# A change to a kernel

A Trainium2 kernel in raw Bass. Each change is traced through the code before it is run; then its result is given, and at the end why.

## The inputs

From the reference program:

~~~python
D_MODEL = 1024
BATCH = 1
SEQ = 512
DEPTH = 1
MEM_LEN = 256
ROPE_THETA = 500000.0
EPS = 1e-6
NEG = -1e30
Q_BLOCK = 128
N_BRANCH = 3
BRANCH_WIDTH = 512
A_HEADS = 8
A_HEAD_DIM = 64
A_ROT = A_HEAD_DIM // 4
IDX_HEADS = 8
IDX_DIM = 64
IDX_ROT = IDX_DIM // 4
TOPK_MAX = 256
B_HEADS = 8
B_NOPE = 64
B_ROPE = 32
B_VDIM = 64
B_QK = B_NOPE + B_ROPE
B_Q_RANK = 384
B_KV_RANK = 256
M_HEADS = 4
M_HEAD_DIM = 128
SPLITS = (
    A_HEADS * A_HEAD_DIM,
    A_HEADS * A_HEAD_DIM,
    A_HEADS * A_HEAD_DIM,
    IDX_HEADS * IDX_DIM,
    IDX_DIM,
    IDX_HEADS,
    BRANCH_WIDTH,
    B_Q_RANK,
    B_KV_RANK,
    B_ROPE,
    BRANCH_WIDTH,
    M_HEADS * M_HEAD_DIM,
    BRANCH_WIDTH,
    N_BRANCH * D_MODEL,
)
D_IN = (4 * A_HEADS * A_HEAD_DIM + IDX_DIM + IDX_HEADS + BRANCH_WIDTH
        + B_Q_RANK + B_KV_RANK + B_ROPE + BRANCH_WIDTH
        + M_HEADS * M_HEAD_DIM + BRANCH_WIDTH + N_BRANCH * D_MODEL)
POOL_WINDOWS = (2, 4, 8, 16)
N_HEADS = 16
def setup_inputs(seed=0):
    out = dict(first_inputs(seed))
    for name, value in second_inputs(seed + 1).items():
        if name != "x":
            out[name + "_2"] = value
    return out
def setup_inputs(seed=0):
    import zlib
    import numpy as np
    out = dict(_drawn_inputs(seed))
    spreads = {}
    factors = {'g_norm': 8.0,
     'g_qn_a': 8.0,
     'g_kn_a': 8.0,
     'g_cq': 8.0,
     'g_ckv': 8.0,
     'g_qn_b': 8.0,
     'g_kn_b': 8.0,
     'g_mem': 8.0,
     'g_qn_m': 8.0,
     'g_kn_m': 8.0,
     'pe_k_2': 64.0,
     'pe_v_2': 30.28,
     'norm_mix_2': 8.0,
     'w_in_2': 5.917,
     'w_pool_2': 6.052,
     'pool_scale_2': 8.0,
     'w_ck1_2': 8.0,
     'w_ck2_2': 8.0,
     'w_cv1_2': 8.0,
     'w_cv2_2': 8.0,
     'w_proj_pool_2': 6.054,
     'w_proj_nsa_2': 8.0,
     'w_out_2': 5.795,
     'norm_mlp_2': 64.0,
     'w_ff1_2': 8.0,
     'w_ff2_2': 8.0}
    for name, (base, spread) in spreads.items():
        noise = np.random.default_rng([zlib.crc32(name.encode()), seed]).standard_normal(out[name].shape)
        drawn = base * np.exp(spread * noise) if base else spread * noise
        out[name] = __import__('jax').numpy.asarray(drawn.astype(out[name].dtype))
    for name, factor in factors.items():
        out[name] = (out[name] * factor).astype(out[name].dtype)
    return out
~~~

## The kernel

This version passes the check below. Parts that the changes do not touch are left out, as marked.

~~~python
from contextlib import ExitStack
import itertools
import numpy as np
import concourse.bass as bass
from concourse import mybir
ALU = mybir.AluOpType
ACT = mybir.ActivationFunctionType
AX = mybir.AxisListType
F32 = mybir.dt.float32
F32R = mybir.dt.float32r
I32 = mybir.dt.int32
P = 128
S = 512
TT = S // P
D = 1024
KT = D // P
# ... lines 17 to 27 left out
GATED, MERGED, XRES = 512, 1536, 3816
# ... lines 29 to 54 left out
IN1_FEATURES = (5, 7, 9)
IN1_TWICE = 1
# ... lines 57 to 63 stand in the diff
ITEMS = (1, 6, 7, 5, 4, 2, 3)
ITEMS_D, ITEMS_P = (6, 1, 7, 5, 4), (2, 3)
# ... lines 66 to 120 left out
def strips_emptied(who, through):
    return sum(who == g for g in STRIPS[:through + 1])
def at(i, count):
    if isinstance(i, int):
        return count(i)
    step = count(2) - count(1)
    return i * step + (count(1) - step)
def wait(eng, sem, value):
    if not isinstance(value, int) or value > 0:
        eng.wait_ge(sem, value)
# ... lines 131 to 164 left out
def two_block_kernel(
# ... lines 166 to 169 left out
    with ExitStack() as ctx:
# ... lines 171 to 174 left out
        def place(name, shape, dt=F32, where=None):
            n = int(np.prod(shape[1:]))
            if where is None:
                where = top[0]
                top[0] += -(-n // 8) * 8
                assert top[0] <= SIZE, (name, top[0])
            return nc.alloc_sbuf_tensor_at(name, shape, dt, offset=base + 4 * where)
        proj = place("proj", [P, TT, GATES])
        projr = place("projr", [P, TT, GATES], F32R, where=0)
        xt_hi = place("xt_hi", [P, KT, S], F32R)
        xt_lo = place("xt_lo", [P, KT, S], F32R)
# ... lines 186 to 189 left out
        E = top[0]
# ... lines 191 to 229 left out
        item_hi, item_lo = {}, {}
# ... lines 231 to 242 left out
        part_sums = [place(f"part_sum{k}", [P, 2, S], where=E - 4096 + 1024 * k) for k in range(3)]
# ... lines 244 to 277 left out
        for name, src, w in (("qb", g_qn_b[0:1, 64:96], 0), ("kb", g_kn_b[0:1, 64:96], 32),
                             ("qa", g_qn_a[0:1, 0:16], 64), ("ka", g_kn_a[0:1, 0:16], 80)):
# ... lines 280 to 286 stand in the diff
        wc2 = place("wc2", [P, 2, 2, 64], where=A + 320)
        hid_t = place("hid_t", [P, 2, P], where=A + 576)
# ... lines 289 to 294 left out
        r_cols = place("r_cols", [P, TT, P], where=top[0])
        r_rows = place("r_rows", [P, S], where=top[0])
        ang = place("ang", [P, 4, TT, 24])
        cos1 = place("cos1", [P, TT, 24])
        sin1 = place("sin1", [P, TT, 24])
# ... lines 300 to 305 stand in the diff
        half = place("half", [P, 8])
        m8 = place("m8", [P, 8])
# ... lines 308 to 319 left out
        queries2 = [queries, [projr[:, h // 2, XRES + S * (h % 2):XRES + S * (h % 2) + S] for h in range(HEADS)]]
        keys2 = [[[k_parts[:, kind, part, :] for part in range(2)] for kind in range(2)],
                 [[projr[:, 2 * kind + part, U2:U2 + S] for part in range(2)] for kind in range(2)]]
        index_keys = [ix_k[:, part, :] for part in range(2)]
        ys_a = (beside[:, :, 32:544], beside[:, :, 544:1056])
        x1_d = nc.dram_tensor("x1_d", (S, D), F32, kind="Internal").ap()
        bank = [ctx.enter_context(nc.psum_tensor(f"bank{i}", [P, 512], F32)) for i in range(8)]
        VEC = dict(norm=0, mem=8, qb=16, kb=17, qa=18, ka=19, qm=20, km=21,
                   mix=22, mlp=30, pool=38, cq=42, ckv=45, pek=47, pev=63)
        names = (
            "x_in", "x_in1", "x_in2", "x_rest", "norm_in", "gains_in", "ident_in", "mem_in", "cst_in", "late_in", "vec_in", "pos_in", "row_in", "xres_in", "spilled", "w1_in", "wc2_in", "w1v_in",
# ... lines 331 to 343 stand in the diff
        landed_lo = [ctx.enter_context(nc.semaphore(f"landed_lo{i}")) for i in range(RING)]
        landed = [ctx.enter_context(nc.semaphore(f"landed{i}")) for i in range(RING)]
        UNITS, PASSES = [], []
        STAGE_UNITS, STAGE_PASSES = {}, {}
        def add_pass(stage, units, **empty):
            STAGE_UNITS.setdefault(stage, [len(UNITS), 0])
            STAGE_PASSES.setdefault(stage, [len(PASSES), 0])
            for j, u in enumerate(units):
                UNITS.append(dict(dict(start=True, stop=True, gate=None, k_lo=None), **u,
# ... lines 353 to 390 left out
        def nsa_unit(g, pair, i, kind, odd):
            h = 2 * pair + odd
            u = dict(q=queries2[g][h][:, i * P:(i + 1) * P], scale=64 ** -0.5, stop=kind == 2,
# ... lines 394 to 400 stand in the diff
        for g in range(2):
            for pair in range(HEADS // 2):
                add_pass("n", [nsa_unit(g, pair, i, kind, odd)
                               for kind in (1, 2) for i in LARGE_SMALL for odd in range(2)],
# ... lines 405 to 519 left out
            sp.wait_ge(sem["half_set"], 1)
# ... lines 521 to 584 left out
                        sp.wait_ge(sem["emptied_d"], strips_emptied("D", STRIP_OUT1 - 3))
# ... lines 586 to 601 left out
                        sp.wait_ge(sem["x_added"], 8)
# ... lines 603 to 624 left out
                        sp.wait_ge(sem["product_done"], f * 7 + (PRODUCTS.index(RAW_FREE[name]) - 6))
# ... lines 626 to 629 left out
            sp.wait_ge(sem["xt_hi"], 24)
            sp.wait_ge(sem["xt_lo"], 24)
# ... lines 632 to 649 left out
            pool.memset(vec_b[0:6, :], 1.0).then_inc(sem["half_set"], 1)
            pool.wait_ge(sem["half_set"], 1)
            pool.memset(half[:], -0.5).then_inc(sem["half_set"], 1)
            pool.wait_ge(sem["half_set"], 2)
            pows = [0]
            def inv_sqrt(n):
                pool.wait_ge(sem["stat_ready"], pows[0] + 1)
                pool.tensor_tensor(rstd[:, 0:n], stat[:, 0:n], half[:, 0:n], ALU.pow).then_inc(sem["pow_done"], 1)
# ... lines 658 to 700 left out
                pool.wait_ge(sem["stat_ready"], pows[0] + 1)
                pool.tensor_tensor(rstd_x[:, c:c + n], stat[:, first:first + n], half[:, 0:n], ALU.pow)\
                    .then_inc(sem["pow_done"], 1)
# ... lines 704 to 716 left out
                pool.wait_ge(sem["emptied_a"], strips_emptied("A", IN1_AT[IN1_FEATURES[n]]))
# ... lines 718 to 769 left out
                pool.wait_ge(sem["item_lo"], at(i, lambda j: 5 * t(j) + 5))
                for m in ITEMS_P:
                    pool.wait_ge(sem["item_hi"], at(i, lambda j: 7 * t(j) + ITEMS.index(m) + 1))
                    pool.tensor_tensor(item_lo[m][:], quarter[item_of[m]][:], item_hi[m][:].bitcast(F32), ALU.subtract)\
                        .then_inc(sem["item_lo_p"], 1)
# ... lines 775 to 784 left out
                pool.wait_ge(sem["stat_of"], t + 1)
                pool.tensor_tensor(rstd[:, t:t + 1], stat[:, t:t + 1], half[:, 0:1], ALU.pow).then_inc(sem["pow_of"], 1)
        @block.tensor
        def _(pe):
# ... lines 789 to 803 left out
            def transposes(pieces):
                def work(b):
                    o = 0
                    for src, k, m in pieces:
                        ins = pe.transpose(b[0:m, o:o + k], src, ident[0:k, 0:k])
                        o += k
                    return ins
                return work
# ... lines 812 to 824 left out
                    pe.wait_ge(sem["emptied_a" if who == "A" else "emptied_d"],
                               at(i, lambda j: strips_emptied(who, strip(j) - 2)))
# ... lines 827 to 885 left out
                    pe.wait_ge(sem["x_added"], 8 * (r - 1) + 4 * (k // 4) + 4)
                transposes([(proj[:, t, XRES + P * k:XRES + P * k + P], P, P) for t in range(TT)])(bank[k if r else k % 4])\
                    .then_inc(sem["x_turned"], 1)
# ... lines 889 to 928 left out
            def raw_parts(r):
                def before(kt):
# ... lines 931 to 934 left out
                    pe.wait_ge(sem["xt_hi"], ready)
                    pe.wait_ge(sem["xt_lo"], ready)
                    if r == 0 and kt in (2, 3):
# ... lines 938 to 946 stand in the diff
                o = bank[b][:, c:c + w["k"].shape[-1]]
                ins = pe.matmul(o, w["q"], w["k"], start=True, stop=w["k_lo"] is None)
                if w["k_lo"] is not None:
                    ins = pe.matmul(o, w["q"], w["k_lo"], start=False, stop=True)
# ... lines 951 to 973 left out
            def strip_left(n):
                pe.wait_ge(sem["emptied_a"], strips_emptied("A", n))
            def strip_scaled(n):
                pe.wait_ge(sem["emptied_d"], strips_emptied("D", n))
# ... lines 978 to 996 left out
                    pe.wait_ge(sem["r1_spread"], 1)
# ... lines 998 to 1049 left out
                    pe.wait_ge(sem["xt_hi"], k + 1)
                    term(xt_hi, w_hi, k, k == 0)
                    pe.wait_ge(sem["xt_lo"], k + 1)
# ... lines 1053 to 1178 left out
                        pe.wait_ge(sem["gate_half"], half_no)
# ... lines 1180 to 1182 left out
                    pe.wait_ge(sem["gate_half"], half_no)
# ... lines 1184 to 1206 left out
                    pe.wait_ge(sem["gate_half"], half_no + 1)
# ... lines 1208 to 1275 left out
                    pe.wait_ge(sem["emptied_a"], strips_emptied("A", STRIP_IN2 + 1))
# ... lines 1277 to 1281 left out
                    pe.wait_ge(sem["emptied_a"], strips_emptied("A", STRIP_IN2 + 2))
                    pe.wait_ge(sem["r_spread"], 1)
                    group("rb", 0, transposes([(r_cols[:, t, :], P, P) for t in range(TT)]))
            def hidden(b):
                for lp in range(16):
                    c = W1C + 256 * (lp % 4)
                    pe.matmul(b[0:64, 0:256], flat[0][:, lp, :], proj[:, lp // 4, c:c + 256], start=lp == 0, stop=lp == 15,
                              skip_group_check=True)
                    ins = pe.matmul(b[64:P, 0:256], flat[1][:, lp, :], w1v[:, lp, :], start=lp == 0, stop=lp == 15,
                                    skip_group_check=True)
                return ins
            def hidden_layers(kt):
                if kt == 3:
                    pe.wait_ge(sem["emptied_a"], strips_emptied("A", STRIP_IN2 + 3))
# ... lines 1296 to 1310 left out
                    pe.wait_ge(sem["emptied_a"], strips_emptied("A", STRIP_IN2 + 4))
# ... lines 1312 to 1347 left out
                    pe.wait_ge(sem["emptied_a"], strips_emptied("A", STRIP_IN2 + 5))
# ... lines 1349 to 1356 left out
                    pe.wait_ge(sem["emptied_d"], strips_emptied("D", STRIP_M2))
# ... lines 1358 to 1420 left out
            def last_strip(s, p0):
# ... lines 1422 to 1424 left out
                h_hi, h_lo = h_last
                for t in range(TT):
# ... lines 1427 to 1433 left out
                    ins.then_inc(sem["tile_done"], 1)
            def product(m, banks, first):
# ... lines 1436 to 1443 left out
                ins.then_inc(sem["product_done"], 1)
            def seven_products(i, parity, t):
                def taken(n):
                    pe.wait_ge(sem["product_added"], at(i, lambda j: 7 * t(j) + n))
                pe.wait_ge(sem["h_hi"], at(i, lambda j: 3 * t(j) + 3))
                pe.wait_ge(sem["h_lo"], at(i, lambda j: 3 * t(j) + 3))
                two, one, three = 4 * parity, 4 * parity + 2, 4 - 4 * parity
                for m in PRODUCTS:
                    n = ITEMS.index(m)
                    pe.wait_ge(sem["item_hi"], at(i, lambda j: 7 * t(j) + n + 1))
                    if m in ITEMS_P:
                        pe.wait_ge(sem["item_lo_p"], at(i, lambda j: 2 * t(j) + ITEMS_P.index(m) + 1))
                    else:
                        pe.wait_ge(sem["item_lo"], at(i, lambda j: 5 * t(j) + ITEMS_D.index(m) + 1))
# ... lines 1458 to 1463 left out
                    elif m == 7:
# ... lines 1465 to 1471 stand in the diff
                        product(4, two, False)
# ... lines 1473 to 1478 left out
            def ff_step(i, parity, t):
                if not isinstance(i, int):
                    pe.wait_ge(sem["product_added"], at(i, lambda j: 7 * t(j) - 1))
                ff_up(i, lambda j: STRIP_FF + 1 + t(j), lambda j: PAIR_FF + 4 + 4 * t(j))
# ... lines 1483 to 1489 stand in the diff
                ff_step(i, 0, lambda j: 2 * j)
            def last_rows(kt):
                if kt % 2 == 0:
                    pe.wait_ge(sem["h_hi"], 22 + kt // 2)
                    pe.wait_ge(sem["h_lo"], 22 + kt // 2)
            pe.wait_ge(sem["product_added"], 48)
            strip(0, lambda j: STRIP_LAST, lambda j: PAIR_LAST, 2, h_last, S, False, before=last_rows)
            pe.wait_ge(sem["product_added"], 49)
            last_strip(STRIP_LAST + 1, PAIR_LAST + 2)
        @block.scalar
        def _(act):
# ... lines 1501 to 1516 left out
            def strip_wait(i, s):
                act.wait_ge(sem["pair_used"], at(i, lambda j: strip_end(s(j))))
                sx = s(i if isinstance(i, int) else 1)
                return bank[strip_banks(sx)]
            def turned_hi(r, k, v, pair=None):
                act.wait_ge(sem["x_turned"], 8 * r + k + 1)
                if r:
                    act.wait_ge(sem["pair_used"], pair + 10)
                act.mul(xt_hi[:, k, :], bank[k if r else k % 4][:], vec[:, v + k:v + k + 1]).then_inc(sem["xt_hi"], 1)
            def row_squares(t, src, c, before):
                wait(act, sem["squares"], before)
                act.activation(junk[:, D:2 * D], src, ACT.Square, accum_out=stat[:, c:c + 1]).then_inc(sem["squares"], 1)
            def empty_in1(j):
                banks = strip_wait(0, lambda _: IN1_AT[j])
# ... lines 1531 to 1533 left out
                ins.then_inc(sem["emptied_a"], 1)
            def empty_mem(b):
                banks = strip_wait(0, lambda _: MEM_AT[b])
                for t in range(2):
                    ins = act.mul(kvm[:, t, S * b:S * b + S], banks[t][:], rstd_x[:, 4 + t:5 + t])
                ins.then_inc(sem["emptied_a"], 1)
            def gate1_tanh(s, g):
                act.wait_ge(sem["emptied_d"], strips_emptied("D", s))
                act.activation(g, g, ACT.Tanh, scale=0.5).then_inc(sem["gate1_tanh"], 1)
# ... lines 1543 to 1550 left out
                act.activation(parts[2 * k][0:64], b[0:64, :], ACT.Copy).then_inc(sem["first_half_hi"], 1)
# ... lines 1552 to 1570 left out
            def gate_tanh(n, c):
# ... lines 1572 to 1580 left out
                ins.then_inc(sem["sq_made"], 1)
            def rank_squares():
                act.wait_ge(sem["emptied_a"], strips_emptied("A", IN1_AT[6]))
# ... lines 1584 to 1586 left out
                                       accum_out=stat2[:, 8 + 4 * n + t:9 + 4 * n + t]).then_inc(sem["cq_squares"], 1)
            def roots(k, src, n):
                act.wait_ge(sem["mean_made"], k + 1)
                act.activation(rstd[:, 0:n], src[:, 0:n], ACT.Sqrt).then_inc(sem["root_made"], 1)
# ... lines 1591 to 1613 left out
            act.wait_ge(sem["sin_in"], 1)
            act.activation(sin1[:], ang[:, 1], ACT.Sin).then_inc(sem["sin_out"], 1)
            act.activation(cos1[:], ang[:, 1], ACT.Sin, scale=0.5).then_inc(sem["sin_out"], 1)
            in1_hi(6)
            act.wait_ge(sem["pow_done"], 1)
# ... lines 1619 to 1631 left out
            act.wait_ge(sem["pow_done"], 2)
# ... lines 1633 to 1666 left out
            act.wait_ge(sem["emptied_a"], strips_emptied("A", MEM_AT[0]))
            act.wait_ge(sem["ix_acc"], 24)
            act.activation(sq_km[:], kvm[:, :, 0:S], ACT.Square).then_inc(sem["sq_made"], 1)
# ... lines 1670 to 1673 left out
            act.wait_ge(sem["emptied_a"], strips_emptied("A", IN1_AT[4]))
# ... lines 1675 to 1692 left out
            act.wait_ge(sem["cq_squares"], 8)
            empty_in1(8)
            act.wait_ge(sem["emptied_a"], strips_emptied("A", IN1_AT[8]))
            act.activation(sq_m[:], proj[:, :, QM:QM + S], ACT.Square).then_inc(sem["sq_made"], 1)
# ... lines 1697 to 1793 left out
                ins.then_inc(sem["emptied_a"], 1)
                act.wait_ge(sem["emptied_a"], strips_emptied("A", STRIP_UQ + 2 * b))
                act.activation(sq_q[:], proj[:, :, QB + 384 * b:QB + 384 * b + 384], ACT.Square).then_inc(sem["b_squares"], 1)
# ... lines 1797 to 1800 left out
                ins.then_inc(sem["emptied_a"], 1)
                act.wait_ge(sem["emptied_a"], strips_emptied("A", STRIP_UKV + 2 * b))
                act.activation(sq_k[:].rearrange("p t (h d) -> p t h d", h=4),
                               proj[:, :, KVB + S * b:KVB + S * b + S].rearrange("p t (h d) -> p t h d", h=4)[:, :, :, 0:64],
                               ACT.Square).then_inc(sem["b_squares"], 1)
# ... lines 1806 to 1838 left out
                    act.wait_ge(sem["emptied_d"], strips_emptied("D", STRIP_MERGE + 3))
# ... lines 1840 to 1896 left out
            def squares(n, b, scratch):
                act.wait_ge(sem["squares"], 3 + 8 * n + 4 * b)
                for k, t in enumerate(OUT_TILES if n < 2 else range(TT)):
                    act.wait_ge(sem["x_added"], 8 * n + 4 * b + k + 1)
                    act.activation(scratch(t), proj[:, t, XRES + S * b:XRES + S * b + S], ACT.Square,
                                   accum_out=stat[:, 4 * b + t:4 * b + t + 1]).then_inc(sem["squares"], 1)
# ... lines 1903 to 2032 left out
            for half_ in range(2):
                ins = act.activation(yn_hi[:, 4 * half_:4 * half_ + 4, :], yn[:, :, S * half_:S * half_ + S], ACT.Copy)
# ... lines 2035 to 2045 left out
            act.wait_ge(sem["pair_used"], strip_end(STRIP_OUT2 - 3))
# ... lines 2047 to 2065 stand in the diff
                    if name in ("b11", "b21", "b22"):
                        act.wait_ge(sem[{"b11": "quarter_in0", "b21": "quarter_in2", "b22": "quarter_in3"}[name]],
                                    at(i, lambda j: 16 * t(j) + 16))
                    else:
                        act.wait_ge(sem["t_made"], at(i, lambda j: 4 * t(j) + ("t1", "b12", "t2", "t4").index(name) + 1))
                    act.activation(item_hi[m][:], quarter[name][:], ACT.Copy).then_inc(sem["item_hi"], 1)
# ... lines 2072 to 2077 stand in the diff
                his(i, lambda j: PAIR_FF + 8 + 4 * t(j))
# ... lines 2079 to 2085 stand in the diff
            squares(2, 0, relu_tile)
            def second_half(t):
                act.wait_ge(sem["y_gained"], t + 1)
                act.wait_ge(sem["pow_of"], t + 1)
                act.mul(proj[:, t, S:2 * S], proj[:, t, S:2 * S], rstd[:, t:t + 1]).then_inc(sem["x_out_a"], 1)
                if t < 2:
                    act.wait_ge(sem["first_gained"], (2, 3)[t])
                    act.mul(proj[:, t, 0:S], proj[:, t, 0:S], rstd[:, t:t + 1]).then_inc(sem["x_out_f"], 1)
                act.wait_ge(sem["x_out_a"], t + 1)
                act.dma_start(out[0, t * P:(t + 1) * P, S:2 * S], proj[:, t, S:2 * S]).then_inc(sem["stored"], 16)
            act.wait_ge(sem["squares"], 3 + 16 + 4)
            for t in range(TT):
                for k in range(2):
                    act.wait_ge(sem["x_added"], 20 + 2 * t + k + 1)
                    c = XRES + S + 256 * k
                    act.activation(proj[:, t, D + 256 * k:D + 256 * k + 256], proj[:, t, c:c + 256], ACT.Square,
                                   accum_out=stat[:, 4 + 4 * k + t:5 + 4 * k + t]).then_inc(sem["squares"], 1)
# ... lines 2103 to 2106 left out
        def _(dve):
            steps = [0]
            def step(ins):
                steps[0] += 1
                ins.then_inc(sem["dve_step"], 1)
                dve.wait_ge(sem["dve_step"], steps[0])
# ... lines 2113 to 2115 left out
            def strip_wait(i, s):
                dve.wait_ge(sem["pair_used"], at(i, lambda j: strip_end(s(j))))
                sx = s(i if isinstance(i, int) else 1)
                return bank[strip_banks(sx)]
# ... lines 2120 to 2130 left out
            def over_rms(k, src, n):
                dve.wait_ge(sem["root_made"], k + 1)
# ... lines 2133 to 2479 left out
            def weigh(strip, first, gated, merged, tiles=(2, 3, 0, 1), final=False):
# ... lines 2481 to 2484 left out
                else:
                    banks = strip_wait(0, lambda j: strip)
                if strip < STRIP_M2:
                    dve.wait_ge(sem["gate1_tanh"], 2 * ((strip - STRIP_MERGE) // 4) + b + 1)
                else:
                    k, b_ = divmod(strip - STRIP_M2 - 2, 4)
                    dve.wait_ge(sem["gate_tanh"], 2 * k + b_ + 1)
# ... lines 2492 to 2495 left out
                if tiles[-1] != 1:
                    ins.then_inc(sem["gate_half"], 1)
                    return
                ins.then_inc(sem["emptied_d"], 1)
                dve.wait_ge(sem["emptied_d"], strips_emptied("D", strip))
# ... lines 2501 to 2508 left out
                dve.sem_inc(sem["gated"], 1)
            def merged_lo(c, n, b):
                for t in (2 * b, 2 * b + 1):
                    dve.wait_ge(sem["mhi"], 4 * n + t + 1)
                    src = mix2[:, 2 * t:2 * t + 2, :] if n else proj[:, t, c:c + D].rearrange("p (a n) -> p a n", a=2)
                    dve.scalar_tensor_tensor(
                        xt_lo[:, 2 * t:2 * t + 2, :], src, 0.5,
                        xt_hi[:, 2 * t:2 * t + 2, :].bitcast(F32), ALU.mult, ALU.subtract).then_inc(sem["mlo"], 1)
            def add_strip(i, s, half_of):
                banks = strip_wait(i, s)
                for t in range(TT):
                    v = proj[:, t, XRES + S * half_of:XRES + S * half_of + S]
                    ins = dve.tensor_tensor(v, v, banks[t][:], ALU.add)
                ins.then_inc(sem["emptied_d"], 1)
            def residual(n, s, b):
# ... lines 2524 to 2530 stand in the diff
                four = lambda m0, tok: (mix2[:, m0:m0 + 4, tok:tok + 256].rearrange("p (a b) n -> p a b n", a=2) if n else
# ... lines 2532 to 2535 left out
                if part == 0:
# ... lines 2537 to 2541 left out
                dve.tensor_tensor(s1, a21, a22, ALU.add).then_inc(sem["row_sums"], 1)
# ... lines 2543 to 2552 left out
            def add_out(n, s, m):
                i = OUT_PRODUCTS.index(m)
                dve.wait_ge(sem["pair_used"], strip_end(s - 1) + 2 * i + 2)
                wait(dve, sem["out_added"], 7 * n + i)
# ... lines 2557 to 2561 left out
                if m in (6, 2, 5, 3):
                    dve.wait_ge(sem["out_added"], 7 * n + i + 1)
                    dve.sem_inc(sem["x_added"], 2)
                if m in (2, 3):
                    dve.sem_inc(sem["emptied_d"], 1)
            def add_and_turn(n, s, v):
# ... lines 2568 to 2575 left out
                dve.wait_ge(sem["squares"], 3 + 8 * n + 8)
                step(dve.tensor_tensor(stat[:, 0:4], stat[:, 0:4], stat[:, 4:8], ALU.add))
                dve.tensor_scalar(stat[:, 0:4], stat[:, 0:4], 1.0 / D, EPS, ALU.mult, ALU.add)\
                   .then_inc(sem["stat_ready"], 1)
                powers[0] += 1
# ... lines 2581 to 2587 stand in the diff
                dve.wait_ge(sem[f"chunk_in{CHUNK_BUFFER[c]}"], 32 * chunk_uses(c))
                dve.tensor_tensor(b11, b12, b11, ALU.subtract).then_inc(sem["chunk_summed"], 1)
# ... lines 2590 to 2622 left out
            def in2_emptied(j):
                dve.wait_ge(sem["emptied_a"], strips_emptied("A", STRIP_IN2 + j))
# ... lines 2625 to 2684 left out
            dve.sem_inc(sem["q_ready"], 1)
            def scale_gates(n, b):
                banks = strip_wait(0, lambda j: STRIP_M2 + 4 * n + b)
# ... lines 2688 to 2690 left out
                ins.then_inc(sem["emptied_d"], 1)
# ... lines 2692 to 2723 left out
                sum_rows(1, b)
            dve.wait_ge(sem["xres_in"], 32)
# ... lines 2726 to 2744 stand in the diff
                dve.wait_ge(sem["h_hi"], at(i, lambda j: 3 * t(j) + 2))
                dve.tensor_tensor(a22_lo[:], a22, a22_hi[:].bitcast(F32), ALU.subtract).then_inc(sem["h_lo"], 1)
                dve.wait_ge(sem["h_hi"], at(i, lambda j: 3 * t(j) + 3))
                dve.tensor_tensor(s_lo[:], h_sums[:], s_hi[:].bitcast(F32), ALU.subtract).then_inc(sem["h_lo"], 1)
            def add_product(i, t, m, banks):
                dve.wait_ge(sem["product_done"], at(i, lambda j: 7 * t(j) + PRODUCTS.index(m) + 1))
                for u in range(2):
                    o = {2: proj[:, u, XRES:XRES + S], 3: proj[:, u, XRES + S:XRES + D],
# ... lines 2753 to 2759 stand in the diff
                        ins = dve.tensor_tensor(part_sums[z][:, u, :], part_sums[z][:, u, :], bank[banks + u][:], ALU.add)
                ins.then_inc(sem["product_added"], 1)
            def weight_sums(i, t):
                t1, t2, t4 = quarter["t1"][:], quarter["t2"][:], quarter["t4"][:]
                b11, b12, b21, b22 = (quarter[n][:] for n in ("b11", "b12", "b21", "b22"))
                dve.wait_ge(sem["quarter_in0"], at(i, lambda j: 16 * t(j) + 16))
                dve.wait_ge(sem["quarter_in1"], at(i, lambda j: 16 * t(j) + 16))
                dve.tensor_tensor(t1, b12, b11, ALU.subtract).then_inc(sem["t_made"], 1)
                dve.wait_ge(sem["quarter_in3"], at(i, lambda j: 16 * t(j) + 16))
                dve.wait_ge(sem["t_made"], at(i, lambda j: 4 * t(j) + 1))
                dve.tensor_tensor(b12, b22, b12, ALU.subtract).then_inc(sem["t_made"], 1)
                dve.tensor_tensor(t2, b22, t1, ALU.subtract).then_inc(sem["t_made"], 1)
                dve.wait_ge(sem["quarter_in2"], at(i, lambda j: 16 * t(j) + 16))
# ... lines 2773 to 2779 stand in the diff
                dve.tensor_tensor(h_sums[:, 3], a12, h_sums[:, 1], ALU.subtract).then_inc(sem["h_summed"], 1)
            def weights_lo(i, t):
                for m in ITEMS_D:
                    dve.wait_ge(sem["item_hi"], at(i, lambda j: 7 * t(j) + ITEMS.index(m) + 1))
                    dve.tensor_tensor(item_lo[m][:], quarter[item_of[m]][:], item_hi[m][:].bitcast(F32), ALU.subtract)\
                       .then_inc(sem["item_lo"], 1)
            def ff_step(i, parity, t):
                two, one, three = 4 * parity, 4 * parity + 2, 4 - 4 * parity
                if not isinstance(i, int):
                    add_product(i, lambda j: t(j) - 1, 3, 4 * parity)
                row_sums(i, t)
                if not isinstance(i, int):
# ... lines 2792 to 2798 stand in the diff
                add_product(i, t, 7, two)
                add_product(i, t, 5, three)
                add_product(i, t, 4, two)
                add_product(i, t, 2, one)
            def step_(i, t, n, ins):
# ... lines 2804 to 2813 stand in the diff
                ff_step(i, 1, lambda j: 2 * j - 1)
                ff_step(i, 0, lambda j: 2 * j)
            for k, half_ in enumerate((slice(0, 2), slice(2, 4))):
                dve.wait_ge(sem["h_hi"], 22 + k)
                dve.tensor_tensor(h_last[1][:, half_], h_raw[:, half_], h_last[0][:, half_].bitcast(F32), ALU.subtract)\
                   .then_inc(sem["h_lo"], 1)
            add_product(7, lambda j: 6, 3, 4)
# ... lines 2821 to 2834 stand in the diff
                dve.tensor_tensor(proj[:, t, 0:S], proj[:, t, XRES:XRES + S], gfin[:, 0:S], ALU.mult)\
                   .then_inc(sem["first_gained"], 1)
            def first_half(t, gained):
                dve.wait_ge(sem["first_gained"], gained)
                dve.wait_ge(sem["pow_of"], t + 1)
                dve.tensor_scalar(proj[:, t, 0:S], proj[:, t, 0:S], rstd[:, t:t + 1], None, ALU.mult)\
                   .then_inc(sem["x_out"], 1)
            for t in range(TT):
# ... lines 2843 to 2849 stand in the diff
                dve.wait_ge(sem["x_added"], 20 + 2 * t + 2)
                dve.tensor_tensor(proj[:, t, S:2 * S], proj[:, t, XRES + S:XRES + 2 * S], gfin[:, S:2 * S], ALU.mult)\
# ... lines 2852 to 2854 left out
                dve.wait_ge(sem["squares"], 23 + 2 * t + 1)
                step(dve.tensor_scalar(stat[:, t:t + 1], stat[:, t:t + 1], stat[:, 4 + t:5 + t], D * EPS, ALU.add, ALU.add))
                dve.wait_ge(sem["squares"], 23 + 2 * t + 2)
                dve.tensor_tensor(stat[:, t:t + 1], stat[:, t:t + 1], stat[:, 8 + t:9 + t], ALU.add)\
                   .then_inc(sem["stat_of"], 1)
# ... lines 2860 to 2881 left out
~~~

## The check

Each version is built for the chip and then run in the instruction-level simulator with its race detector on. The run must end, and the outputs must be finite and agree with the reference within bounds. A version can fail by a data race, a semaphore race, a deadlock, NaN or inf, wrong values, a read of memory that it has not written, or a refusal by the build. The simulator fills memory that was never written with NaN and refuses most reads of bytes that still belong to an earlier tile.

## Change 1, to the kernel above

~~~diff
--- before.py
+++ after.py
@@ -57,7 +57,7 @@
 STRIP_GATE0, STRIP_UQ, STRIP_UKV, STRIP_GATE1, STRIP_MERGE, STRIP_OUT1, STRIP_IN2, STRIP_M2, STRIP_OUT2, STRIP_FF = (
     12, 13, 14, 17, 16, 28, 30, 36, 44, 46)
 STRIPS = ("A" * 12 + "D" + "AAAA" + "D" + "DD" + "DDDD" * 2 + "DD" + "A" * 6 + "D" * 8 + "DD"
-          + "D" * 8 + "DD")
+          + "A" * 8 + "DD")
 PAIRS_OF = [4] * 13 + [2, 1, 2, 1] + [4] + [2, 2] + [4, 4, 2, 2] * 2 + [10, 4] + [4] * 6 + [4, 4, 2, 2, 4, 4, 4, 4] + [10, 4] + [4] * 8 + [2, 2]
 PAIR_LAST, STRIP_LAST = PAIR_FF + 32, STRIP_FF + 8
 PRODUCTS = (6, 1, 7, 5, 4, 2, 3)
@@ -280,7 +280,6 @@
             rows[name] = (place("row_" + name, [P, src.shape[1]], where=top[0] - 512 + w), src)
         A = top[0]
         allow = place("allow", [P, 1280 - P])
-        r_squared = place("r_squared", [P, S], where=A)
         kcv = place("kcv", [32, 2, 2, 64], where=A)
         cmp_rows = place("cmp_rows", [P, 2, S], where=A)
         kc_t = place("kc_t", [P, 2, 32], where=A + 1088)
@@ -300,6 +299,7 @@
         stat = place("stat", [P, 64])
         stat2 = place("stat2", [P, 32])
         newton = place("newton", [P, 64])
+        r_squared = newton[:, 0:TT]
         kr_sq = place("kr_sq", [P, TT])
         rstd = place("rstd", [P, 64])
         rstd_x = place("rstd_x", [P, 8])
@@ -331,13 +331,13 @@
             "pool_in", "wpool_in", "fin_in", "stored",
             "hi_made", "lo_made", "pair_used", "emptied_a", "emptied_d",
             "group_done", "group_a", "group_d",
-            "squares", "sq_made", "cq_squares", "b_squares", "mean_made", "root_made", "gate_half", "x_added", "x_turned", "xt_hi", "xt_lo", "r1_spread", "first_half_hi", "gate1_tanh", "r_spread", "r_turned", "r_kept", "gate_tanh", "tile_done", "stat_of", "pow_of", "stat_ready", "pow_done", "dve_step", "sin_in", "sin_out", "half_set",
+            "squares", "sq_made", "cq_squares", "b_squares", "mean_made", "root_made", "gate_half", "x_added", "x_turned", "xt_hi", "xt_lo", "r1_spread", "first_half_hi", "gate1_tanh", "r_spread", "gate_tanh", "tile_done", "stat_of", "pow_of", "stat_ready", "pow_done", "dve_step", "sin_in", "sin_out", "half_set",
             "ready_for_t", "qk_ready", "cq_ready", "b_ready", "kc_ready", "q_ready", "ix_scores", "ix_relu", "ix_acc", "z_scaled", "z_ready", "z_tanh",
             "scores", "masked", "exps", "rsums", "normed", "probs_t", "copied_a", "copied_d", "applied", "o_emptied",
             "strip_half", "heads_turned", "heads_a", "heads_d", "cmp_scores", "cmp_evicted", "cmp_turned", "cmp_taken", "cmp_shifted", "cmp_exp", "cmp_rsum", "cmp_normed", "cmp_t", "cmp_copied_a", "cmp_copied_d",
             "y_moved", "yn_hi", "yn_lo", "ysa_hi", "ysa_lo", "ys_hi", "ys_lo", "gated", "merged_in", "mhi", "mlo",
             "tanh_in", "tanh_out", "flats", "hid_in", "h_hi", "h_lo", "h_summed", "half_sums",
-            "quarter_in0", "quarter_in1", "quarter_in2", "quarter_in3", "t_made", "item_hi", "item_lo", "item_lo_p", "u_made", "r_squared", "product_done", "product_added", "sums_joined",
+            "quarter_in0", "quarter_in1", "quarter_in2", "quarter_in3", "t_made", "item_hi", "item_lo", "item_lo_p", "relu", "h_made", "product_done", "product_added", "sums_joined",
             "zeros_set", "keys_twice", "chunk_in0", "chunk_in1", "chunk_summed", "chunk_hi", "chunk_lo", "chunk_out0", "chunk_out1", "row_sums", "sums_hi", "sums_lo", "out_added",
             "first_hi", "first_lo", "y_gained", "x_out", "x_out_f", "x_out_a", "first_gained")
         sem = {n: ctx.enter_context(nc.semaphore(n)) for n in names}
@@ -394,7 +394,7 @@
                      start=pair % 2 == 0 and i == LARGE_SMALL[0] and kind == 1,
                      gate=gsig[:, i, 24 * g + 3 * h + kind:24 * g + 3 * h + kind + 1])
             vc = (VS2, VW2)[kind - 1] + 64 * g
-            k_hi, k_lo = (part[:, 0:max(i + 1, 2) * P] for part in keys2[g][kind - 1])
+            k_hi, k_lo = (part[:, 0:(i + 1) * P] for part in keys2[g][kind - 1])
             u.update(k=k_hi, k_lo=k_lo, n=(i + 1) * P, mask=causal_mask(i),
                      v=[proj[:, t, vc:vc + 64] for t in range(i + 1)])
             return unit(h, i, **u)
@@ -938,9 +938,6 @@
                         pe.wait_ge(sem["xt_lo"], 2 * kt - 2)
                         turn_x(0, 2 * kt)
                         turn_x(0, 2 * kt + 1)
-                    if r == 2 and kt == 7:
-                        pe.wait_ge(sem["r_spread"], 2)
-                        transposes([(r_cols[:, t, :], P, P) for t in range(TT)])(bank[4]).then_inc(sem["r_turned"], 1)
                 return before
             def scores(u, b, c=0):
                 w = UNITS[u]
@@ -1465,7 +1462,7 @@
                         taken(1)
                         product(7, two, False)
                     elif m == 5:
-                        pe.wait_ge(sem["emptied_d"], at(i, lambda j: strips_emptied("D", STRIP_FF + 1 + t(j))))
+                        pe.wait_ge(sem["emptied_a"], at(i, lambda j: strips_emptied("A", STRIP_FF + 1 + t(j))))
                         product(5, three, True)
                     elif m == 4:
                         taken(3)
@@ -1483,7 +1480,6 @@
                 seven_products(i, parity, t)
             ff_up(0, lambda j: STRIP_FF, lambda j: PAIR_FF,
                   before=raw_parts(2))
-            pe.wait_ge(sem["r_kept"], 1)
             ff_step(0, 0, lambda j: 0)
             with pe.Fori(1, 4) as i:
                 ff_step(i, 1, lambda j: 2 * j - 1)
@@ -2047,19 +2043,27 @@
             merged_hi(1, lambda t: mix2[:, 2 * t:2 * t + 2, :])
             raw_hi(1, VEC["mlp"], PAIR_OUT2, PAIR_FF, S, relu_tile)
             next_hi(PAIR_FF + 5, S)
-            act.wait_ge(sem["r_turned"], 1)
-            act.activation(r_rows[:], bank[4][:], ACT.Copy).then_inc(sem["r_kept"], 1)
             for q in range(6, 8):
                 next_hi(PAIR_FF + q, S)
             h_raw = proj[:, :, 3200:3712]
             def rows_hi(i, t):
-                act.wait_ge(sem["emptied_d"], at(i, lambda j: strips_emptied("D", STRIP_FF + t(j))))
+                act.wait_ge(sem["h_made"], at(i, lambda j: t(j) + 1))
                 if not isinstance(i, int):
                     act.wait_ge(sem["product_done"], at(i, lambda j: 7 * t(j)))
                 act.activation(a1_hi[:], h_raw[:, :, 0:256], ACT.Copy).then_inc(sem["h_hi"], 1)
                 act.activation(a22_hi[:], h_raw[:, 2:4, 256:512], ACT.Copy).then_inc(sem["h_hi"], 1)
                 act.wait_ge(sem["h_summed"], at(i, lambda j: t(j) + 1))
                 act.activation(s_hi[:], h_sums[:], ACT.Copy).then_inc(sem["h_hi"], 1)
+            def hidden(i, f):
+                banks = strip_wait(i, lambda j: STRIP_FF + f(j))
+                wait(act, sem["h_lo"], at(i, lambda j: 3 * f(j)))
+                wait(act, sem["h_summed"], at(i, f))
+                for m in range(4):
+                    ins = act.activation(h_raw[:, m, :], banks[m][:], ACT.Relu)
+                    if m == 3:
+                        ins.then_inc(sem["emptied_a"], 1)
+                act.wait_ge(sem["emptied_a"], at(i, lambda j: strips_emptied("A", STRIP_FF + f(j))))
+                act.sem_inc(sem["relu"], 1)
             def items_hi(i, t):
                 for m in ITEMS:
                     name = item_of[m]
@@ -2072,6 +2076,7 @@
             def ff_step(i, t):
                 if isinstance(i, int):
                     items_hi(i, t)
+                hidden(i, t)
                 rows_hi(i, t)
                 if not isinstance(i, int):
                     items_hi(i, t)
@@ -2079,7 +2084,8 @@
             ff_step(0, lambda j: 0)
             with act.Fori(1, 7) as i:
                 ff_step(i, lambda j: j)
-            act.wait_ge(sem["emptied_d"], strips_emptied("D", STRIP_FF + 7))
+            hidden(7, lambda j: j)
+            act.wait_ge(sem["h_made"], 8)
             act.wait_ge(sem["pair_used"], PAIR_LAST)
             for half_ in (slice(0, 2), slice(2, 4)):
                 act.activation(h_last[0][:, half_], h_raw[:, half_], ACT.Copy).then_inc(sem["h_hi"], 1)
@@ -2524,7 +2530,8 @@
                 banks = strip_wait(0, lambda j: s + b)
                 for t in range(TT):
                     v = proj[:, t, XRES + S * b:XRES + S * b + S]
-                    dve.tensor_tensor(v, v, banks[t][:], ALU.add).then_inc(sem["x_added"], 1)
+                    dve.scalar_tensor_tensor(v, banks[t][:], r_squared[:, t:t + 1], v, ALU.mult, ALU.add)\
+                       .then_inc(sem["x_added"], 1)
                 dve.wait_ge(sem["x_added"], 8 * n + 4 * b + 4)
                 dve.sem_inc(sem["emptied_d"], 1)
             def sum_rows(n, part):
@@ -2581,7 +2588,10 @@
                 for k in range(4, 8):
                     turned_lo(n + 1, k, v)
                 dve.wait_ge(sem["pow_done"], powers[0])
-                dve.tensor_copy(r_cols[:], rstd[:, 0:4].unsqueeze(2).to_broadcast([P, TT, P])).then_inc(sem["r_spread"], 1)
+                if n == 0:
+                    dve.tensor_copy(r_cols[:], rstd[:, 0:4].unsqueeze(2).to_broadcast([P, TT, P])).then_inc(sem["r_spread"], 1)
+                else:
+                    step(dve.tensor_tensor(r_squared, rstd[:, 0:4], rstd[:, 0:4], ALU.mult))
             def sum_chunk(c):
                 raw_ = chunk[CHUNK_BUFFER[c]][0]
                 b11, b12, b21, b22 = (raw_[:, k, :] for k in range(4))
@@ -2726,19 +2736,9 @@
             add_and_turn(1, STRIP_OUT2, VEC["mlp"])
             h_raw = proj[:, :, 3200:3712]
             a11, a12, a21, a22 = h_raw[:, 0:2, 0:256], h_raw[:, 2:4, 0:256], h_raw[:, 0:2, 256:512], h_raw[:, 2:4, 256:512]
-            def hidden(i, f):
-                banks = strip_wait(i, lambda j: STRIP_FF + f(j))
-                wait(dve, sem["h_hi"], at(i, lambda j: 3 * f(j)))
-                wait(dve, sem["h_lo"], at(i, lambda j: 3 * f(j)))
-                for m in range(4):
-                    ins = dve.scalar_tensor_tensor(h_raw[:, m, :], banks[m][:], 0.0, r_squared[:], ALU.max, ALU.mult)
-                ins.then_inc(sem["u_made"], 1)
             def square(i, f):
-                banks = strip_wait(i, lambda j: STRIP_FF + f(j))
-                dve.wait_ge(sem["u_made"], at(i, lambda j: f(j) + 1))
-                for m in range(4):
-                    ins = dve.scalar_tensor_tensor(h_raw[:, m, :], banks[m][:], 0.0, h_raw[:, m, :], ALU.max, ALU.mult)
-                ins.then_inc(sem["emptied_d"], 1)
+                dve.wait_ge(sem["relu"], at(i, lambda j: f(j) + 1))
+                dve.tensor_tensor(h_raw, h_raw, h_raw, ALU.mult).then_inc(sem["h_made"], 1)
             def rows_lo(i, t):
                 dve.wait_ge(sem["h_hi"], at(i, lambda j: 3 * t(j) + 1))
                 dve.tensor_tensor(a1_lo[:], h_raw[:, :, 0:256], a1_hi[:].bitcast(F32), ALU.subtract).then_inc(sem["h_lo"], 1)
@@ -2753,7 +2753,8 @@
                          4: proj[:, 2 + u, XRES:XRES + S], 5: proj[:, 2 + u, XRES + S:XRES + D]}.get(m)
                     z = {1: 0, 6: 1, 7: 2}.get(m)
                     if o is not None:
-                        ins = dve.tensor_tensor(o, o, bank[banks + u][:], ALU.add)
+                        r = 2 * (m in (4, 5)) + u
+                        ins = dve.scalar_tensor_tensor(o, bank[banks + u][:], r_squared[:, r:r + 1], o, ALU.mult, ALU.add)
                     elif isinstance(i, int):
                         ins = dve.tensor_copy(part_sums[z][:, u, :], bank[banks + u][:])
                     else:
@@ -2773,7 +2774,7 @@
                 dve.wait_ge(sem["t_made"], at(i, lambda j: 4 * t(j) + 3))
                 dve.tensor_tensor(t4, b21, t2, ALU.subtract).then_inc(sem["t_made"], 1)
             def row_sums(i, t):
-                dve.wait_ge(sem["emptied_d"], at(i, lambda j: strips_emptied("D", STRIP_FF + t(j))))
+                dve.wait_ge(sem["h_made"], at(i, lambda j: t(j) + 1))
                 dve.tensor_tensor(h_sums[:, 2], a11, a21, ALU.subtract)
                 step_(i, t, 0, dve.tensor_tensor(h_sums[:, 0], a21, a22, ALU.add))
                 step_(i, t, 1, dve.tensor_tensor(h_sums[:, 1], h_sums[:, 0], a11, ALU.subtract))
@@ -2792,7 +2793,6 @@
                     weight_sums(i, t)
                 rows_lo(i, t)
                 weights_lo(i, t)
-                hidden(i, lambda j: t(j) + 1)
                 add_product(i, t, 6, two)
                 square(i, lambda j: t(j) + 1)
                 add_product(i, t, 1, one)
@@ -2804,10 +2804,6 @@
                 ins.then_inc(sem["half_sums"], 1)
                 dve.wait_ge(sem["half_sums"], at(i, lambda j: 2 * t(j) + n + 1))
             weight_sums(0, lambda j: 0)
-            dve.wait_ge(sem["r_kept"], 1)
-            dve.tensor_tensor(r_squared[:], r_rows[:], r_rows[:], ALU.mult).then_inc(sem["r_squared"], 1)
-            dve.wait_ge(sem["r_squared"], 1)
-            hidden(0, lambda j: 0)
             square(0, lambda j: 0)
             ff_step(0, 0, lambda j: 0)
             with dve.Fori(1, 4) as i:
@@ -2821,14 +2817,18 @@
             dve.wait_ge(sem["fin_in"], 16)
             step(dve.tensor_scalar(gfin[:], gfin[:], D ** 0.5, None, ALU.mult))
             dve.wait_ge(sem["product_added"], 49)
-            upper, lower = proj[:, 0:2, XRES:XRES + D], proj[:, 2:4, XRES:XRES + D]
-            for v, z in ((upper[:, :, S:D], 0), (lower[:, :, 0:S], 0), (lower[:, :, S:D], 0)):
-                ins = dve.tensor_tensor(v, v, part_sums[z][:], ALU.add)
-            ins.then_inc(sem["sums_joined"], 1)
+            def join(z, row, c):
+                for u in range(2):
+                    t = 2 * row + u
+                    v = proj[:, t, XRES + S * c:XRES + S * c + S]
+                    ins = dve.scalar_tensor_tensor(v, part_sums[z][:, u, :], r_squared[:, t:t + 1], v, ALU.mult, ALU.add)
+                return ins
+            join(0, 0, 1)
+            join(0, 1, 0)
+            join(0, 1, 1).then_inc(sem["sums_joined"], 1)
             dve.wait_ge(sem["sums_joined"], 1)
-            for v, z in ((upper[:, :, S:D], 1), (lower[:, :, S:D], 2)):
-                ins = dve.tensor_tensor(v, v, part_sums[z][:], ALU.add)
-            ins.then_inc(sem["sums_joined"], 1)
+            join(1, 0, 1)
+            join(2, 1, 1).then_inc(sem["sums_joined"], 1)
             dve.wait_ge(sem["sums_joined"], 2)
             residual(2, STRIP_LAST, 0)
             def gain_first(t):
@@ -2843,7 +2843,8 @@
                 dve.wait_ge(sem["tile_done"], t + 1)
                 for k in range(2):
                     v = proj[:, t, XRES + S + 256 * k:XRES + S + 256 * k + 256]
-                    dve.tensor_tensor(v, v, bank[4 * ((STRIP_LAST + 1) % 2) + t][:, 256 * k:256 * k + 256], ALU.add)\
+                    dve.scalar_tensor_tensor(v, bank[4 * ((STRIP_LAST + 1) % 2) + t][:, 256 * k:256 * k + 256],
+                                             r_squared[:, t:t + 1], v, ALU.mult, ALU.add)\
                        .then_inc(sem["x_added"], 1)
                 if 0 < t < TT - 1:
                     gain_first(2 * (t - 1))
~~~

### Trace

**1. Inventory, in diff order.**
- `STRIPS`: the eight FF strips go from "D" to "A", so `emptied_a`/`emptied_d` counts change.
- `r_squared`: a [P, S] tile at `A` becomes `newton[:, 0:TT]`.
- `names`: drops `r_turned`, `r_kept`, `u_made`, `r_squared`; adds `relu`, `h_made`.
- `nsa_unit`: key slices become `(i + 1) * P`.
- PE: the transpose of `r_cols` into bank 4 and the wait on `r_kept` go; product 5 waits on `emptied_a`.
- ACT: the copy to `r_rows` goes; `hidden` moves here (PSUM strips to `h_raw`, Relu); `rows_hi` waits on `h_made`.
- DVE: `residual`, `add_product`, `join` and the last strip scale by `r_squared[:, t]`; `square` becomes an SBUF product; `row_sums` waits on `h_made`.

**2. Strip counts.** String indices: 0-11 A, 12 D, 13-16 A, 17-29 D, 30-35 A, 36-45 D, 46-53 now A, 54-55 D. A's through 45 number 22, so `strips_emptied("A", STRIP_FF + f)` is 23 + f: 23 for f=0, 26 for f=3, 30 for f=7. ACT increments once per `hidden`, eight times, which matches. PE's `strips_emptied(who, strip(j) - 2)` in the loop covers strips 48-53, looking back to 46-51, all A; strip 47 looks back to 45, D. The linear forms hold.

**3. Is the algebra still right?** Old h was r² relu(u)², with r² along the token columns. New h omits r², and the product rows are tokens. `h_sums[:, 1]` mixes upper and lower tokens, but the seven-product identity holds for unscaled h, and each output quadrant is scaled as a whole. `r = 2 * (m in (4, 5)) + u` gives tiles 0,1 for products 2,3 and tiles 2,3 for 4,5. `join(0,0,1)`, `join(0,1,0)`, `join(0,1,1)`, `join(1,0,1)`, `join(2,1,1)` match the old upper/lower slices. The residual and the last strip use `r_squared[:, t:t+1]` as well. The scale is consistent everywhere.

**4. Is `r_squared` written first and legal?** `step(dve.tensor_tensor(r_squared, rstd[:, 0:4], rstd[:, 0:4], ALU.mult))` runs for n=1, after `pow_done`, and `step` waits for it; every reader is on DVE, later. A [P, 1] pointer scalar is legal, and each new instruction has at most one tensor from PSUM. Other users of `newton` after this point lie among omitted lines.

**5. Key slices.** For i=0 the matmul now writes 128 columns instead of 256, and the unit has `n=(i + 1) * P` = 128. The output width follows `w["k"].shape[-1]`. Columns past n lose their data, and n does not call for them.

**6. Can the new waits deadlock?** Start: DVE `weight_sums(0)`, then `square(0)` waits `relu` ≥ 1. ACT does `items_hi(0)` (needs `t_made`, already given), `hidden(0)` (zero-valued waits dropped), `rows_hi(0)` waiting `h_made` ≥ 1. Middle, t=3: DVE gives `h_summed` 4 and `h_lo` 12, then `add_product(6)`, then `square(4)` waiting `relu` ≥ 5; ACT `hidden(4)` waits `h_lo` ≥ 12 and `h_summed` ≥ 4, already available. End: `hidden(7)` waits `h_lo` ≥ 21, then `h_made` ≥ 8 follows. No cycle appears.

**7. `h_raw` reuse.** ACT overwrites it after `h_lo` ≥ 3f and `h_summed` ≥ f. DVE gave those after its reads, and `h_lo` after waiting for `h_hi`, so ACT's own earlier reads are covered. `act.sem_inc(sem["relu"], 1)` follows a wait on the completed `emptied_a`. `square` then reads finished data.

**8. Which PSUM banks does ACT's `hidden` read?** `strip_wait` on ACT says `sx = s(i if isinstance(i, int) else 1)` and `return bank[strip_banks(sx)]`: with a register index the banks are fixed at build time from j=1. `hidden` passes `lambda j: STRIP_FF + f(j)`, and ACT's loop is `with act.Fori(1, 7) as i: ff_step(i, lambda j: j)`. So sx = 47 on all six trips.

Strip banks alternate with parity. The last strip is read at `bank[4 * ((STRIP_LAST + 1) % 2) + t]`; and in PE's t=0 step, `three = 4 - 4 * parity` = 4 must wait for strip 47, placing strip 47 in banks 4-7. Strip 48 is therefore in banks 0-3.

Does the loop unroll by two anywhere on ACT? PE and DVE do: `Fori(1, 4)` with `ff_step(i, 1, 2*j - 1)` and `ff_step(i, 0, 2*j)`. ACT does not; formerly its loop read no FF strip from PSUM. Trips: f=1 reads 4-7 (right), f=2 reads 4-7 (needs 0-3), f=3 right, f=4 wrong, f=5 right, f=6 wrong. `hidden(0)` and `hidden(7)` use integer indices and are right.

**9. What else touches banks 4-7 during f=2?** PE at t=1 has parity 1: `two` = 4, `one` = 6, `three` = 0. Products 6 and 1 write banks 4-7 after `h_hi` ≥ 6, `h_lo` ≥ 6 and the items. ACT's `hidden(2)` waits for `pair_used` of strip 48, `h_lo` ≥ 6 and `h_summed` ≥ 2. The items precede `hidden(2)` on ACT, but nothing orders products 6 and 1 against these reads: within the seven products PE waits on `emptied_a` only at product 5. So TensorE writes and ScalarE reads of the same bank and quadrants are unordered. The Trainium skill's PSUM page states that such a pairing raises a collision and gives the reader wrong data. DVE's `add_product` of product 6 also reads banks 4-5 then.

**10. The other side.** Product 5 at t=1 writes bank 0 after `emptied_a` ≥ 25, although strip 48's contents in banks 0-3 were never read. Even without the race, relu would be taken of the wrong data, so the values would be wrong too.

**11. Weighing.** Scale, counts, joins and progress close. The parity fault is present on every run from ACT's second loop trip. It should appear first as an unordered PSUM access in banks 4-7, caught by the race detector before any output comparison; wrong values would be the consequence behind it. The forecast is a data race.

Verdict before the run: it fails with a data race (chance of passing: 4 in 100).

### Result

The version failed with a data race.

~~~text
PsumBankConflict: PSUM bank conflict (core 0): Activation READ(bank4) and the earlier PE WRITE(bank4) both use PSUM bank 4, partitions 0-31, and nothing orders them: the earlier instruction is PE instruction #5889 and engine Activation is only synchronized with PE instructions through #5880.
Prior Instruction I-9070 :  PE Matmult out=[dt.float32@bank4_set:[[512, 128], [1, 512]]] in=[dt.float32r@item_hi6_113_set+512:[[1024, 128], [1, 512]], dt.float32r@s_lo_117_set+768:[[2048, 128], [1, 128]]] start_tensor_calc=False stop_tensor_calc=True tile_size=(128, 128) tile_position=(0, 0) 
Current Instruction I-11281 : ACT Activation wait:S[h_summed]>=R[Activation_Activation___fori_11267_i_snap_11270] out=[dt.float32@proj_49_set+3200:[[19360, 128], [1, 512]]] in=[dt.float32@bank4_set:[[512, 128], [1, 512]], 0, 1, 0] func=ActivationFunctionType.Relu 
~~~

## Trying a fix

Steps 8 and 9 found it: the Relu I-11281 reads bank 4 in ACT's `Fori(1, 7)`, against PE's #5889, ordered only through #5880. The repair must give each parity its own call site; unrolling by two, as PE and DVE do, supplies it.

~~~diff
--- before.py
+++ after.py
@@ -2083,6 +2083,7 @@
                 his(i, lambda j: PAIR_FF + 8 + 4 * t(j))
             ff_step(0, lambda j: 0)
-            with act.Fori(1, 7) as i:
-                ff_step(i, lambda j: j)
+            with act.Fori(1, 4) as i:
+                ff_step(i, lambda j: 2 * j - 1)
+                ff_step(i, lambda j: 2 * j)
             hidden(7, lambda j: j)
             act.wait_ge(sem["h_made"], 8)
~~~

The two calls cover f=1 to 6 and resolve strips 47 and 48, so reads alternate between banks 4-7 and 0-3. Product 5 then waits for the reads of the banks it writes, and product 6 follows `h_hi` of the earlier strip. Printed counts stay linear with doubled steps. Remaining risks are left-out lines of `his`, whose ring slots likely repeat every four pairs, and later uses of `newton`. A pass is likelier than not. Chance of passing: 83 in 100.

The patched version passed the check.

The run confirms that the unrolled loop passes, and with it the kept A strips, `r_squared` scaling and `newton` placement; no chip ran the patched version. It cures the fault: odd and even strips get their own bank lists, with no wait added and no part of the change given up. The four-pair repeat of `his` in the forecast is a guess at left-out lines, and the pass does not prove that period.

## Why change 1 failed

The deciding rule is in ACT's `strip_wait`: `sx = s(i if isinstance(i, int) else 1)` picks the bank list once, at build, while its wait follows the loop register. One call site with a register index can therefore serve only strips of one parity. Before the change, `hidden` and `square` stood in DVE's loop, which already has a call per parity, so the same build-time rule picked the right banks there.

A chip is harmed too. The Trainium skill's PSUM page says that a ScalarE read meeting a TensorE write in one bank and quadrant raises `PSUM_COLLISION` and mostly returns wrong data. Even where the two do not meet, banks 4-7 do not hold the strip that an even trip needs.

The trace in hindsight. The forecast of a data race was right. Step 8 decided it, by putting 1 into `s` and running the six trips; step 9 foresaw the pair in the message, a ScalarE read against a TensorE product in banks 4-7.

Step 8 had to infer the alternation, because `strip_banks` is not printed; the message and the pass of the patched version support it. Step 4 left other users of `newton` open, and the patched version, which keeps `r_squared` there, settles that for the check. Step 10's second consequence, relu of the wrong data, follows from the code, but the result shown reports only the race.

To carry over. When a PSUM read moves into another engine's runtime loop, evaluate by hand which banks the build-time index picks and which banks each trip needs. Where the banks are picked at build and the strips rotate through them, the loop body needs one copy for each place in the rotation; here that is one per parity, as PE's and DVE's loops have.
